# A change to a kernel

A Trainium2 kernel in Tile. Each change is traced through the code before it is run; then its result is given, and at the end why.

## The inputs

From the reference program:

~~~python
D_MODEL = 1024
BATCH = 1
SEQ = 256
DEPTH = 2
D_MIX = D_MODEL
HEAD_DIM = 64
N_Q_HEADS = 8
N_KV_HEADS = 2
GQA_GROUP = N_Q_HEADS // N_KV_HEADS
D_ATTN = N_Q_HEADS * HEAD_DIM
D_KV = N_KV_HEADS * HEAD_DIM
WINDOW = 128
ATT_BLOCK = 128
N_BUCKETS = 32
MAX_DISTANCE = 128
D_CONV = D_MIX // 4
CONV_WIDTH = 3
D_SGU = D_MIX // 4
SGU_GROUPS = 4
SGU_GROUP_DIM = D_SGU // SGU_GROUPS
SGU_CHUNK = 128
IN_SPLITS = (D_ATTN, D_KV, D_KV, D_CONV, D_CONV, D_CONV, D_SGU, D_SGU)
D_IN = D_ATTN + 2 * D_KV + 3 * D_CONV + 2 * D_SGU
PEER_HEADS = 8
PEER_TOPK = 16
N_KEYS = 128
N_EXPERTS = N_KEYS * N_KEYS
PEER_QDIM = 256
PEER_HALF = PEER_QDIM // 2
PEER_TOKEN_BLOCK = 128
EPS = 1e-6
NEG_INF = -1e30
kernel_name = "hybrid_conv_swa_sgu_peer_adaln"
_drawn_inputs = setup_inputs
def setup_inputs(seed: int = 0) -> dict:
    key = jax.random.key(seed)
    ks = jax.random.split(key, 20)
    f32 = jnp.float32
    nrm = lambda k, shape, s: jax.random.normal(k, shape, f32) * s
    return {
        "x": nrm(ks[0], (BATCH, SEQ, D_MODEL), 1.0),
        "c": nrm(ks[1], (BATCH, D_MODEL), 1.0),
        "rel_bias": nrm(ks[2], (N_BUCKETS, N_Q_HEADS), 0.5),
        "w_ada": nrm(ks[3], (DEPTH, D_MODEL, 6 * D_MODEL), 0.5 * D_MODEL ** -0.5),
        "b_ada": nrm(ks[4], (DEPTH, 6 * D_MODEL), 0.02),
        "norm1_g": 1.0 + nrm(ks[5], (DEPTH, D_MODEL), 0.02),
        "norm2_g": 1.0 + nrm(ks[6], (DEPTH, D_MODEL), 0.02),
        "w_in": nrm(ks[7], (DEPTH, D_MODEL, D_IN), D_MODEL ** -0.5),
        "q_norm_g": 1.0 + nrm(ks[8], (DEPTH, HEAD_DIM), 0.02),
        "k_norm_g": 1.0 + nrm(ks[9], (DEPTH, HEAD_DIM), 0.02),
        "attn_sink": nrm(ks[10], (DEPTH, N_Q_HEADS), 0.5),
        "conv_w": nrm(ks[11], (DEPTH, CONV_WIDTH, D_CONV), CONV_WIDTH ** -0.5),
        "sgu_w": nrm(ks[12], (DEPTH, SGU_GROUPS, SGU_CHUNK, SGU_CHUNK), SGU_CHUNK ** -0.5),
        "sgu_b": 1.0 + nrm(ks[13], (DEPTH, SGU_GROUPS, SGU_CHUNK), 0.02),
        "out_norm_g": 1.0 + nrm(ks[14], (DEPTH, D_MIX), 0.02),
        "w_out": nrm(ks[15], (DEPTH, D_MIX, D_MODEL), D_MIX ** -0.5),
        "peer_wq": nrm(ks[16], (DEPTH, D_MODEL, PEER_HEADS * PEER_QDIM), D_MODEL ** -0.5),
        "peer_sub_keys": nrm(ks[17], (DEPTH, PEER_HEADS, 2, N_KEYS, PEER_HALF), PEER_HALF ** -0.5),
        "peer_down": nrm(ks[18], (DEPTH, N_EXPERTS, D_MODEL), D_MODEL ** -0.5),
        "peer_up": nrm(ks[19], (DEPTH, N_EXPERTS, D_MODEL), 0.5 * PEER_HEADS ** -0.5),
    }
def setup_inputs(seed=0):
    import zlib
    import numpy as np
    out = dict(_drawn_inputs(seed))
    spreads = {}
    factors = {'norm1_g': 5.384,
     'norm2_g': 8.0,
     'q_norm_g': 8.0,
     'k_norm_g': 8.0,
     'attn_sink': 8.0,
     'sgu_b': 8.0,
     'out_norm_g': 6.218}
    for name, (base, spread) in spreads.items():
        noise = np.random.default_rng([zlib.crc32(name.encode()), seed]).standard_normal(out[name].shape)
        drawn = base * np.exp(spread * noise) if base else spread * noise
        out[name] = __import__('jax').numpy.asarray(drawn.astype(out[name].dtype))
    for name, factor in factors.items():
        out[name] = (out[name] * factor).astype(out[name].dtype)
    return out
~~~

## The kernel

This version passes the check below. Parts that the changes do not touch are left out, as marked.

~~~python
from collections import deque
from contextlib import ExitStack
import concourse.bass as bass
import concourse.tile as tile
from concourse import mybir
from concourse._compat import with_exitstack
from concourse.masks import make_identity
F32 = mybir.dt.float32
F32R = mybir.dt.float32r
F16 = mybir.dt.float16
U32 = mybir.dt.uint32
AF = mybir.ActivationFunctionType
OP = mybir.AluOpType
AX = mybir.AxisListType
P = 128
DEPTH = 2
S = 256
DC = 8
D = 1024
# ... lines 20 to 29 left out
IN_ORDER = ('q0', 'q1', 'kv', 'sv', 'cc', 'ch', 'cb', 'su')
WHOLE_IN = ((0, 1, 2, 3, 4, 5, 6, 7, 8, 9, 10, 11, 12, 13, 14, 15), (0, 1))
WHOLE_PQ = (0, 1)
WHOLE_OUT = ((4, 5), ())
OUT_ORDER = ((4, 5, 1, 0, 2, 6, 7, 3), (4, 5, 0, 3, 2, 1, 6, 7))
PLAN0 = ((5, 'qk_sums'), (7, 'k_norm lg01'), (8, 'exp sm01'), (9, 'v_tok lg00 sm00'), (10, 'lg10 lg11'), (11, 'pt01 pt00 cz'), (12, 'sm11 inv0 sm10 sg'), (13, 'pt10 pt11 pv0 inv1 ao0'), (14, 'cy as0 gs4 pv1 an0'), (15, 'gn4 mix'), (16, 'ao1 as1 sqrt'), (18, 'an1'), (19, 'gs6'), (20, 'gn6'))
# ... lines 36 to 42 stand in the diff
WHERE_LAG = 3
SETS_LAG = 6
SETS_KNOWN = 22
D_FIRST = 8
DOT_SLOW = 0.3
DOT_RATE = (0.85, 0.92)
# ... lines 49 to 59 stand in the diff
FOLD_LAG = 4
FILL = 1.5
FILL_DOWN = (2.2, 2.1)
FIRST = 6
# ... lines 64 to 70 stand in the diff
    assert off == n and len(out) <= 3
# ... lines 72 to 78 stand in the diff
    work = ctx.enter_context(tc.tile_pool(name="work", bufs=1))
    rest_of = ctx.enter_context(tc.tile_pool(name="rest", bufs=1))
    psum = ctx.enter_context(tc.tile_pool(name="psum", bufs=1, space=bass.MemoryType.PSUM))
    dram = ctx.enter_context(tc.tile_pool(name="dram", bufs=1, space=bass.MemoryType.DRAM))
    ident = consts.tile([P, P], F32, name="ident")
    make_identity(nc, ident)
# ... lines 85 to 91 left out
    nc.vector.scalar_tensor_tensor(centre, bdiag, -1.0 / 64, ident, op0=OP.mult, op1=OP.add)
# ... lines 93 to 110 left out
    pairs = rest_of.tile([P, 2, S - min(DENSE)], F32, name="pairs")
    fold = [rest_of.tile([P, S - t], F32, name=f"fold{n}") for n, t in enumerate(DENSE)]
    for n, t in enumerate(DENSE):
        for off, m in token_sets(S - t):
            nc.vector.tensor_reduce(fold[n][:, off:off + m], ident.rearrange("p (g n) -> p n g", n=m), op=OP.add,
                                    axis=AX.X)
    pair_in = [dram.tile([S - t, 2, P], F32, name=f"pair_in{n}") for n, t in enumerate(DENSE)]
    dot_in = [dram.tile([S - t, D], F32, name=f"dot_in{n}") for n, t in enumerate(DENSE)]
    x_dram = dram.tile([P, DC * S], F32, name="x_dram")
    def region(at, *shape):
        n = 1
        for s in shape:
            n *= s
        v = flat[:, at:at + n]
        if len(shape) == 2:
            v = v.rearrange("p (a b) -> p a b", b=shape[1])
        elif len(shape) == 3:
            v = v.rearrange("p (a b c) -> p a b c", b=shape[1], c=shape[2])
        return v
    X = region(56 * S, DC, S)
# ... lines 131 to 133 left out
    R_HF = region(104 * S, DC, S)
# ... lines 135 to 148 left out
    R_PT = region(76 * S, 6, 4 * P)
    R_VN = region(88 * S, 2, 256)
    R_MX = region(92 * S, 2, S)
    R_H = region(37 * S, DC, S)
    R_QT = region(64 * S, 16, S)
# ... lines 154 to 161 stand in the diff
    R_OH = region(104 * S, 4, S).rearrange("p a b -> p (a b)").bitcast(F16).rearrange(
        "p (h i k) -> p h i k", h=8, i=16)
    R_TE = region(64 * S, 16, S).rearrange("p a b -> p (a b)").bitcast(F16).rearrange(
        "p (b h j i k) -> p b h j i k", b=2, h=8, j=2, i=16)
    R_TS = region(112 * S, 2, 8 * 32)
# ... lines 167 to 169 left out
    jobs = deque()
    ready = deque()
# ... lines 172 to 178 left out
    scale_at = rest_of.tile([P, DC], F32, name="scale_at")
    nc.vector.tensor_scalar(scale_at, vec[:, 0, V_ADA + SC1:V_ADA + SC1 + DC], 1.0, None, op0=OP.add)
    for half in range(2):
        ps = psum.tile([P, 512], F32, name="g", tag="g", bufs=2)
        nc.tensor.matmul(ps, ones[0:1, 0:1].to_broadcast([1, P]), R_C[:, half * 512:(half + 1) * 512],
# ... lines 184 to 189 stand in the diff
        unit = []
        last = []
        open = {}
        seq = []
        later = []
        aside = 0
        asides = deque()
        limits = []
        starts = []
        ring = []
    def dma_ahead(upto):
# ... lines 201 to 207 stand in the diff
                if half == 0:
                    Src.open[unit] = stream.tile([P, 2, D], F32, name="raw", tag="raw", bufs=UNITS)
                raw = Src.open[unit][:, half, :]
            if kind == "pair":
                pass
            elif len(src.shape) == 3 and kind in ("whole", "second"):
                raw_to = Src.open[unit]
                if kind == "second":
# ... lines 216 to 218 left out
            else:
                nc.sync.dma_start(raw, src)
            raws[Src.loaded] = raw
            Src.loaded += 1
    fills = deque(), deque()
    def run_fill(budget):
        Src.credit = min(budget, Src.credit + budget)
        while (fills[0] or fills[1]) and Src.credit > 0:
            cost, fn = (fills[1] or fills[0]).popleft()
            fn()
            Src.credit -= cost
    def ada_chunk(layer, col, raw):
        nc.vector.scalar_tensor_tensor(raw, raw, 1.0, cact, op0=OP.mult, op1=OP.mult,
                                            accum_out=mods[layer][:, col:col + 1])
# ... lines 233 to 236 left out
    def ada_end(layer, col, n):
        if (col + 1) % n == 0:
            lo = col + 1 - n
            m = mods[layer][:, lo:lo + n]
            if n == 1 and SC1 <= lo < SC1 + 8:
                nc.vector.tensor_scalar(m, m, scale_at[:, lo - SC1:lo - SC1 + 1],
                                        vec[:, layer, V_N1 + lo - SC1:V_N1 + lo - SC1 + 1], op0=OP.add, op1=OP.mult)
                return
            nc.vector.tensor_add(m, m, vec[:, layer, V_ADA + lo:V_ADA + lo + n])
            if lo // 8 in (SC1 // 8, SC2 // 8):
                at = lo % 8 + (V_N1 if lo // 8 == SC1 // 8 else V_N2)
                nc.vector.scalar_tensor_tensor(m, m, 1.0, vec[:, layer, at:at + n], op0=OP.add, op1=OP.mult)
# ... lines 249 to 251 left out
    def load_more(k):
        while Src.loaded < min([len(Src.seq)] + Src.limits) and (
                Src.unit[Src.loaded] is None or before(Src.loaded) <= Src.ring[k + 1] - 2):
            dma_ahead(Src.loaded + 1)
    def cast_step(late=None):
# ... lines 257 to 260 left out
        while Src.later and before(Src.later[0][0]) <= Src.ring[k + 1] - 1 - QUEUE_LAG:
            nc.scalar.dma_start(*Src.later.pop(0)[1:])
        kind, _, arg = Src.seq[k]
        raw = raws.pop(k)
        Src.cast += 1
        if kind == "aside":
            Src.asides.append((k, lambda: ada_chunk(arg[0], arg[1], raw)))
        elif kind == "ada":
            ada_chunk(arg[0], arg[1], raw)
        elif kind == "first":
            pass
# ... lines 272 to 279 stand in the diff
                else:
                    nc.vector.scalar_tensor_tensor(lo, raw, arg, hi.bitcast(F32), op0=OP.mult,
                                                   op1=OP.subtract)
            with tc.high_priority(offset=AHEAD):
                if arg is None:
                    nc.scalar.copy(hi, raw)
                else:
                    nc.scalar.activation(hi, raw, AF.Copy, scale=arg)
                if late is None:
                    low()
                else:
                    late.append(low)
            ready.append((hi, lo))
        load_more(k)
        return True
    def run_aside(least=4):
        if Src.asides and Src.asides[0][0] <= Src.cast - least:
            Src.asides.popleft()[1]()
    def run_late(late):
        while late:
            late.pop(0)()
    def next_chunk(ahead=2, late=None):
        while len(ready) < 1 + ahead and cast_step(late):
            pass
        return ready.popleft()
    def ada(layer, groups, kind="ada"):
        return [(kind, w_ada[layer, p], (layer, p)) for g in groups for p in range(8 * g, 8 * g + 8)]
    def mix(a, b, first=0, last=None):
        last = len(a) if last is None else last
# ... lines 309 to 315 left out
    def mats(src, layer, n, kind="mat"):
        return [(kind, src[layer, p], None) for p in range(n)]
    seq = []
    for layer in range(DEPTH):
# ... lines 320 to 330 left out
        dn, un = ([("pair", None, None) if n % 2 else ("second" if n % 4 == 0 else "whole", w[layer, n // 2], None)
                   for n in range(128)] for w in (down, up))
        for n, at in enumerate(AHEAD_AT):
            c = AHEAD_FIRST + n
            dn[c] = ("early", down[layer, c // 2, :, c % 2, :], region(at * S, D))
        aside = ada(1, [0, 1, 2, 3, 4] if layer + 1 < DEPTH else [5], "aside")
        for n, at in reversed(tuple(enumerate(ASIDES_AT[layer]))):
            dn.insert(at, aside[n])
        if layer + 1 < DEPTH:
            un = mix(un, aside[len(ASIDES_AT[layer]):], *ASIDES_UP)
        Src.starts.append(len(seq))
        seq += dn + un
    Src.seq = seq
    for t in seq:
        Src.ring.append(Src.ring[-1] + was if Src.ring else 0)
        was = t[0] not in ("early", "aside", "first")
    Src.ring.append(Src.ring[-1] + was)
    for n, t in enumerate(seq):
        if t[0] in ("early", "aside", "first"):
# ... lines 350 to 359 left out
    def products(dst, w, cols, k, start, stop, **kw):
        hi, lo = w
        if lo is None:
            nc.tensor.matmul(dst, hi[:, cols], k[0], start=start, stop=stop, **kw)
            return
        nc.tensor.matmul(dst, hi[:, cols], k[0], start=start, stop=False, **kw)
        nc.tensor.matmul(dst, lo[:, cols], k[0], start=False, stop=False, **kw)
        nc.tensor.matmul(dst, hi[:, cols], k[1], start=False, stop=stop, **kw)
    def part(w, whole, d):
        return (whole[:, d, :],) if w[1] is None else (hh[:, 0, d, :S], hh[:, 1, d, :S])
# ... lines 370 to 373 left out
    def bank(tag, bufs):
        return psum.tile([P, 512], F32, name=tag, tag=tag, bufs=bufs)
    def rstd(dst, ss, n):
        nc.scalar.activation(dst, ss, AF.Sqrt, scale=1.0 / n, bias=eps)
# ... lines 378 to 384 left out
    def preload(func, after):
        nc.scalar.activation(spare, after, func, scale=0.0, bias=eps)
    def updates(acc, mod, g):
        return [lambda d=d: nc.vector.scalar_tensor_tensor(
            X[:, d, :], acc[d // 2][:, (d % 2) * S:(d % 2 + 1) * S], mod[:, g + d:g + d + 1], X[:, d, :],
            op0=OP.mult, op1=OP.add) for d in range(DC)]
# ... lines 391 to 394 left out
    def inv_rms(ss):
        r = work.tile([P, 2], F32, name="rn", tag="rn", bufs=2)
        rstd(r, ss[:, :2], D)
        return spread(r)[:, :S]
    def scaled(dst, mod, sc, sh, rs, d):
        nc.vector.scalar_tensor_tensor(R_H[:, d, :], X[:, d, :], mod[:, sc + d:sc + d + 1], rs,
                                       op0=OP.mult, op1=OP.mult)
        nc.scalar.activation(dst, R_H[:, d, :], AF.Identity, bias=mod[:, sh + d:sh + d + 1])
    def first_norm():
# ... lines 404 to 408 left out
        def step(d):
            for _ in range(3):
                cast_step()
            scaled(R_HF[:, d, :], mods[0], SC1, SH1, rs, d)
        return step
    def bridge(layer, sc, sh, update, late):
        mod = mods[layer]
        w = [next_chunk(ahead=0)[0] for _ in range(2)]
        ps = [bank("ch", 2) for _ in range(2)]
# ... lines 418 to 430 left out
        for d in range(DC):
            update[d]()
        for d in range(DC):
            nc.scalar.activation(R_U[:, d, :S], X[:, d, :], AF.Copy, scale=mod[:, sc + d:sc + d + 1])
# ... lines 435 to 440 left out
        run_late(late)
# ... lines 442 to 445 left out
        r = work.tile([P, 2], F32, name="rn", tag="rn", bufs=2)
        rstd(r, ss[:, :2], D)
# ... lines 448 to 451 left out
        shift = work.tile([P, 2], F32, name="shift", tag="shift", bufs=2)
# ... lines 453 to 459 left out
        def scale(d):
# ... lines 461 to 466 left out
        def second_pair(dst):
            w = [next_chunk(ahead=0), next_chunk(ahead=0)]
            scale(0)
            make(0)
            make(1)
            for d in range(DC):
                if d % 2 == 0 and d + 2 < DC:
                    scale(d + 2)
                    make(d + 2)
                    make(d + 3)
                if d == 4:
                    cast_step(late)
# ... lines 479 to 482 left out
            run_late(late)
# ... lines 484 to 491 left out
    def tables(layer, after=None):
        if after is not None:
# ... lines 494 to 496 left out
        q.dma_start(R_BIAS, rel_bias)
        q.dma_start(R_SW, sgu_w[layer])
        q.dma_start(R_SB, sgu_b[layer])
        return lambda: tables_rest(layer)
    def tables_rest(layer):
# ... lines 502 to 504 left out
        qg = work.tile([P, 1], F32, name="qg", tag="qg", bufs=1)
        nc.vector.tensor_scalar(qg, vec[:, layer, V_QG:V_QG + 1], 0.125, None, op0=OP.mult)
        return qg
# ... lines 508 to 512 left out
    def mixing(layer, qg, update=None, late=None):
        mod = mods[layer]
        def first_q(y, shift):
            b = work.tile([P, 2], F32, name="sq", tag="sq", bufs=1)
            nc.vector.tensor_scalar(b, shift, qg, None, op0=OP.mult)
            for j in range(2):
                nc.scalar.activation(R_P[:, j, :], y[:, j, :], AF.Identity, scale=qg, bias=b[:, j:j + 1])
                nc.scalar.activation(R_SQ[:, j, :], y[:, j, :], AF.Square, bias=shift[:, j:j + 1])
        def evac(n, ps):
            pair = GROUPS.index(IN_ORDER[n])
            if pair < 2:
                nc.scalar.activation(R_P[:, 2 * pair:2 * pair + 2, :].rearrange("p a b -> p (a b)"), ps,
                                     AF.Copy, scale=qg)
                nc.scalar.activation(R_SQ[:, 2 * pair:2 * pair + 2, :].rearrange("p a b -> p (a b)"), ps,
                                     AF.Square)
            else:
                nc.scalar.activation(R_P[:, 2 * pair:2 * pair + 2, :].rearrange("p a b -> p (a b)"), ps,
                                     AF.Copy)
                if pair == 2:
                    nc.scalar.activation(R_SQ[:, 4, :], ps[:, :S], AF.Square)
        rq = work.tile([P, 20], F32, name="rq", tag="rq", bufs=1)
        def qk_sums():
            ss = bank("g", 2)
            for b in range(2):
                for c in range(5):
                    at = (b * 4 + c) * 2 if c < 4 else 16 + 2 * b
                    nc.tensor.matmul(ss[:, at:at + 2], R_SQ[:, c, b * P:(b + 1) * P], bdiag[:, 0:128:64],
                                     start=True, stop=True)
            rstd(rq, ss[:, :20], 64)
        def k_norm():
# ... lines 543 to 548 left out
            nc.vector.scalar_tensor_tensor(R_KN[:, 0, :], R_P[:, 4, :], vec[:, layer, V_KG:V_KG + 1],
                                           ps[:, :S], op0=OP.mult, op1=OP.mult)
# ... lines 551 to 556 left out
        ms = [work.tile([P, 4, 8], F32, name=f"m{b}", tag=f"m{b}", bufs=1) for b in range(2)]
        sink = vec[:, layer, V_SINK:V_SINK + 8]
        def logits(b, kv):
            w = P if b == 0 else S
            per = 512 // w
            rows = slice(64 * kv, 64 * kv + 64)
            for c0 in range(0, 4, per):
                ps = bank("acc", 4)
                for c in range(c0, c0 + per):
                    nc.tensor.matmul(ps[:, (c - c0) * w:(c - c0 + 1) * w],
                                     R_P[rows, c, b * P:(b + 1) * P], R_KN[rows, 0, :w],
                                     start=True, stop=True)
                for c in range(c0, c0 + per):
                    h, at = 4 * kv + c, (b * 4 + c) * 2 + kv
                    nc.vector.scalar_tensor_tensor(ls[b][:, h, :], ps[:, (c - c0) * w:(c - c0 + 1) * w],
                                                   rq[:, at:at + 1], R_BIAS[:, h, S - w:],
                                                   op0=OP.mult, op1=OP.add)
        def softmax(b, kv):
            m, hs = ms[b], slice(4 * kv, 4 * kv + 4)
            nc.vector.tensor_reduce(m[:, 0, hs], ls[b][:, hs, :], op=OP.max, axis=AX.X)
            nc.vector.tensor_tensor(m[:, 0, hs], m[:, 0, hs], sink[:, hs], op=OP.max)
            nc.vector.tensor_scalar(m[:, 1, hs], m[:, 0, hs], -1.0, None, op0=OP.mult)
            nc.vector.tensor_sub(m[:, 2, hs], sink[:, hs], m[:, 0, hs])
            for h in range(4 * kv, 4 * kv + 4):
                nc.scalar.activation(ls[b][:, h, :], ls[b][:, h, :], AF.Exp, bias=m[:, 1, h:h + 1],
                                     accum_out=m[:, 3, h:h + 1])
# ... lines 583 to 585 left out
        def p_trans(b, kv):
            for sb in range(b + 1):
# ... lines 588 to 591 left out
                at = kv if b == 0 else 2 + 2 * sb + kv
                nc.scalar.copy(R_PT[:, at, :], ps)
        pvs = {}
        def pv(b, kv):
            if kv == 0:
                pvs[b] = bank("acc", 4)
            rows = slice(64 * kv, 64 * kv + 64)
            for sb in range(b + 1):
                at = kv if b == 0 else 2 + 2 * sb + kv
# ... lines 601 to 624 left out
        def whole_norm(chunks, t, r):
            for c in chunks:
                nc.vector.scalar_tensor_tensor(R_M[:, c, t], R_Y[:, c, t], vec[:, layer, V_OG + c:V_OG + c + 1],
                                               r, op0=OP.mult, op1=OP.mult)
# ... lines 629 to 642 left out
        def sgu_norm():
            ps = bank("g", 2)
            for b in range(2):
                for c in range(2):
                    at = (2 * b + c) * P
                    nc.tensor.matmul(ps[:, at:at + P], R_P[:, 6 + c, b * P:(b + 1) * P], centre,
                                     start=True, stop=True)
            st = work.tile([P, 8], F32, name="st", tag="st", bufs=1)
            vn = R_VN.rearrange("p b (g c) -> p (b g) c", g=4)
            nc.scalar.activation(vn, ps.rearrange("p (g c) -> p g c", g=8), AF.Square)
            nc.vector.tensor_reduce(st, vn, op=OP.add, axis=AX.X)
# ... lines 654 to 656 left out
        def sgu_mix():
            ps = bank("g", 2)
            for c in range(2):
                for b in range(2):
                    at = (2 * c + b) * P
                    for g in range(2):
                        rows = slice(64 * g, 64 * g + 64)
                        nc.tensor.matmul(ps[rows, at:at + P],
# ... lines 665 to 670 left out
        def conv_z():
            nc.vector.tensor_mul(R_Z[:, :, 2:], R_P[:, 8:10, :], R_P[:, 10:12, :])
            for c in range(2):
                wv = lambda j: vec[:, layer, V_CONV + 3 * c + j:V_CONV + 3 * c + j + 1]
                nc.vector.tensor_scalar(R_CV[:, c, :], R_Z[:, c, 0:S], wv(0), None, op0=OP.mult)
                for j in (1, 2):
                    nc.vector.scalar_tensor_tensor(R_CV[:, c, :], R_Z[:, c, j:j + S], wv(j), R_CV[:, c, :],
                                                   op0=OP.mult, op1=OP.add)
        def conv_y():
            nc.vector.tensor_mul(R_Y[:, 4:6, :], R_CV, R_P[:, 12:14, :])
        def group_sums(a):
# ... lines 682 to 687 left out
            r = work.tile([P, 2], F32, name="rg", tag="rg", bufs=2)
# ... lines 689 to 699 left out
        bufs = {}
        def chunk(n):
            if n % 2 == 0:
                bufs[n // 2] = bank("ch", 2)
            chunk_mm(bufs[n // 2][:, (n % 2) * S:(n % 2 + 1) * S], next_chunk())
# ... lines 705 to 724 left out
        plan = {at: names.split() for at, names in (PLAN0, PLAN1)[layer]}
        def run_tasks(at):
            for name in plan.get(at, ()):
                tasks[name]()
        if layer == 0:
# ... lines 730 to 732 left out
            qg = tables(0, R_HF[:, 4, 0:1])()
            for n, ps in enumerate(pss):
                evac(n, ps)
        else:
            first = 4
            outputs, second_pair = bridge(layer, SC1, SH1, update, late)
# ... lines 739 to 744 left out
        for n in range(2, 16):
            if n >= first:
                chunk(n)
                if n % 2 == 1:
                    evac(n // 2, bufs[n // 2])
            run_tasks(n)
        run_tasks(16)
        acc = [bank("acc", 4) for _ in range(4)]
        late = []
        for n, k in enumerate(OUT_ORDER[layer]):
            if n == 4:
                nc.gpsimd.dma_start(R_KEYS, keys[layer])
            if n < 7:
                w = next_chunk()
            else:
# ... lines 760 to 762 left out
                cast_step(late)
# ... lines 764 to 768 left out
        return updates(acc, mod, G1), late
    known = []
    def retrieval(layer, update, late):
        known.clear()
        T = DENSE[layer]
# ... lines 774 to 812 left out
        def ranks():
# ... lines 814 to 822 left out
            nc.vector.tensor_scalar(g, p, 15.5, -8.0, op0=OP.is_gt, op1=OP.mult)
            nc.vector.scalar_tensor_tensor(u, u, 1.0, g, op0=OP.add, op1=OP.mult)
# ... lines 825 to 830 left out
        def times(b, j):
            index = R_TE[:, 1, :, j] if b else narrowed[:, :, j, :, None].to_broadcast([P, 8, 16, 16])
            nc.vector.tensor_tensor(R_OH, R_OH, index, op=OP.mult)
# ... lines 834 to 842 left out
        def gate():
            g = sel[:, 2, :].rearrange("p (h k) -> p h k", h=8)
            nc.vector.tensor_reduce(red[:, :8], g, op=OP.add, axis=AX.X)
            nc.vector.reciprocal(red[:, :8], red[:, :8])
            nc.vector.tensor_mul(g, g, red[:, :8][:, :, None].to_broadcast([P, 8, 16]))
        def choose():
            nc.vector.scalar_tensor_tensor(chosen[:, 0, :], sel[:, 1, :], float(P), sel[:, 0, :], op0=OP.mult,
                                           op1=OP.add)
            nc.vector.tensor_copy(chosen[:, 1, :], sel[:, 2, :])
        def to_picks(b):
# ... lines 853 to 856 left out
            at = picks[:, b * P // 4:(b + 1) * P // 4]
            g = ps[:, 2 * P:3 * P]
            high = R_HIGH[:, b, :]
            nc.scalar.activation(high, g, AF.Copy, scale=GATE_SCALE)
            nc.scalar.copy(parts[:, 0, t], high)
            nc.scalar.copy(at[:, :, 1, :], ps[:, P:2 * P].rearrange("p (g t) -> p g t", t=4))
            nc.scalar.copy(at[:, :, 0, :], ps[:, 0:P].rearrange("p (g t) -> p g t", t=4))
            return lambda: nc.vector.scalar_tensor_tensor(parts[:, 1, t], g, GATE_SCALE, high, op0=OP.mult,
                                                          op1=OP.subtract)
        def scores(pair):
            ps = bank("g", 2)
            for b in range(2):
                for j in range(2):
                    hp = 2 * pair + j
                    at = (2 * b + j) * P
                    nc.tensor.matmul(ps[:, at:at + P], R_QT[:, hp, b * P:(b + 1) * P],
# ... lines 873 to 877 left out
        outputs, second_pair = bridge(layer, SC2, SH2, update, late)
# ... lines 879 to 885 left out
        preload(AF.Gelu, R_H[:, DC - 1, 0:1])
# ... lines 887 to 889 left out
        Src.limits = [Src.starts[layer] + AHEAD_FIRST + n for n in (9, 12)]
# ... lines 891 to 898 left out
        def rest():
            scores(7)
            Src.limits.pop(0)
# ... lines 902 to 924 left out
    def experts(layer, rest):
        T = DENSE[layer]
        TS = S - T
        SETS = token_sets(TS)
        NG = T // 4
        acts = flat[:, :P * T].rearrange("p (i t) -> p i t", t=T)
# ... lines 931 to 941 stand in the diff
        def release(row):
            if not any(row is r for r in retired):
                free.append(row)
        def dot_rows():
            for half in range(2):
                ps = bank("g", 2)
                for d in range(4):
                    nc.tensor.transpose(ps[:TS, d * P:(d + 1) * P], R_HX[:, 4 * half + d, T:], ident)
                nc.scalar.copy(R_DROW[:TS, half * 512:(half + 1) * 512], ps[:TS, :])
        def dot_spread(s):
            off, n = SETS[s]
            for h in range(P // n):
                nc.gpsimd.dma_start(R_DX[s][h * n:(h + 1) * n, :], R_DROW[off:off + n, :])
        def spread_picks(s):
            off, n = SETS[s]
            for h in range(P // n):
                nc.gpsimd.dma_start(pairs[h * n:(h + 1) * n, :, off:off + n],
                                    chosen[T - P + off:T - P + off + n, :, h * n:(h + 1) * n])
        def spread_rest():
            nc.gpsimd.dma_start(pair_in[layer], chosen[T - P:, :, :])
            nc.gpsimd.dma_start(dot_in[layer], R_DROW[:TS, :])
            for s in range(1, len(SETS)):
                off, n = SETS[s]
                for c in range(2):
                    src = pair_in[layer][off:off + n, c, :].rearrange("t (h k) -> h t k", k=n)
                    nc.gpsimd.dma_start(pairs[:, c, off:off + n], src)
                src = dot_in[layer][off:off + n, :]
                src = bass.AP(tensor=src.tensor, offset=src.offset, ap=[[0, P // n]] + list(src.ap))
                nc.gpsimd.dma_start(R_DX[s], src)
        def where(s):
# ... lines 972 to 1008 stand in the diff
            vals = picks[:, g].rearrange("p k (a b) -> p (k a) b", b=2)
            nc.vector.tensor_tensor(both, iota2[:, None, :, :].to_broadcast([P, 4, P, 2]),
                                    vals[:, :, None, :].to_broadcast([P, 4, P, 2]), op=OP.is_equal)
        def factors(g):
            tile4 = R_ON[g % 2]
# ... lines 1014 to 1017 left out
            for i in range(2):
                nc.scalar.activation(og[0][:, 0, i, :], oh[:, 0, i, :], AF.Copy,
                                     scale=parts[:, 0, t + i:t + i + 1])
                nc.scalar.activation(og[1][:, 0, i, :], oh[:, 0, i, :], AF.Copy,
                                     scale=parts[:, 1, t + i:t + i + 1])
                nc.scalar.activation(og[0][:, 1, i, :], oh[:, 1, i, :], AF.Copy,
                                     scale=parts[:, 0, t + 2 + i:t + 3 + i])
                nc.scalar.activation(og[1][:, 1, i, :], oh[:, 1, i, :], AF.Copy,
                                     scale=parts[:, 1, t + 2 + i:t + 3 + i])
            onehots[g] = on, og
        def gate_mm(g):
            on, og = onehots.pop(g)
# ... lines 1030 to 1036 left out
        def gate_use(g, ps, done):
            v = ps.rearrange("p (t i) -> p i t", t=4)
            a = acts[:, :, 4 * g:4 * g + 4]
            if done < 128:
                nc.scalar.activation(a[:, done:], v[:, done:], AF.Copy, scale=1.0 / GATE_SCALE)
            if done:
                nc.vector.scalar_tensor_tensor(a[:, :done], a[:, :done], 1.0 / GATE_SCALE, v[:, :done],
                                               op0=OP.mult, op1=OP.mult)
        def gelu(pair, ps, tdone):
            i = 2 * pair
            v = ps.rearrange("p (i t) -> p i t", i=2)
            if tdone < T:
                nc.scalar.activation(acts[:, i:i + 2, tdone:], v[:, :, tdone:T], AF.Gelu)
            if tdone:
                tmp = region(120 * S + pair % 2 * 2 * T, 2, T)
                nc.scalar.activation(tmp[:, :, :tdone], v[:, :, :tdone], AF.Gelu)
                return tmp
            return None
        def act_use(pair, tmp, tdone):
            if tmp is not None:
# ... lines 1057 to 1068 stand in the diff
            def folds(d):
                for s, (off, n) in enumerate(SETS):
                    at = (d % 2) * S + T + off
                    nc.tensor.matmul(acc[d // 2][:, at:at + n], R_SUM[s][:, d * P:(d + 1) * P], fold[layer][:, off:off + n],
                                     start=False, stop=True, skip_group_check=True)
            free.extend(SLOTS_UP)
# ... lines 1075 to 1086 stand in the diff
                        run_aside(1)
                if i == 127 and layer + 1 < DEPTH:
                    cast_step()
                    cast_step(late)
                for d in range(DC):
                    add(i, d, u)
                    if i == 127 and d >= FOLD_LAG:
                        folds(d - FOLD_LAG)
                if i == 120 and layer + 1 < DEPTH:
                    preload(AF.Sqrt, acts[:, i, 0:1])
                if i == 64 * S // T + 5:
                    nc.sync.dma_start(X.rearrange("p a b -> p (a b)"), x_dram)
                if i == 56 * S // T + 4 and layer + 1 < DEPTH:
                    others = tables(layer + 1)
                if i == 124 and layer + 1 < DEPTH:
                    qg = others()
            for d in range(DC - FOLD_LAG, DC):
                folds(d)
# ... lines 1105 to 1111 stand in the diff
        shown = 0
        gdone = 0
        made = 0
        make = False
        compared = []
        waiting = []
        pend = deque()
        start = None
        for i in range(128):
# ... lines 1121 to 1123 left out
            chunk_mm(ps[:, j * S:(j + 1) * S], next_chunk(), T, R_HX)
            while waiting:
                g, gp = waiting.pop(0)
                gate_use(g, gp, 2 * pair)
                gdone = g + 1
            if j == 1:
                tdone = 4 * gdone
                pend.append((pair, gelu(pair, ps, tdone), tdone))
                if len(pend) > 1:
                    act_use(*pend.popleft())
            while compared:
                factors(compared.pop(0))
# ... lines 1136 to 1139 left out
            make = False
            if i == 0:
                for n in range(min(FIRST_LOWER, len(fills[0]))):
                    fills[0].popleft()[1]()
                rest()
            if i == 2:
# ... lines 1146 to 1152 stand in the diff
                known_to[0] = SETS[0][1]
                fetch()
            if start is None:
                run_fill(FILL_DOWN[layer] if begin is None else FILL_DOWN[layer] - 1.2 * DOT_SLOW)
            if known:
                known_at.append((i + PICKS_LAG, known.pop()))
                if begin is None:
                    begin = i
                    spread_picks(0)
            while lower and lower[0][0] <= i:
                lower.pop(0)[1]()
            while known_at and known_at[0][0] <= i:
                lower.append((i + LOWER_LAG, known_at.pop(0)[1]()))
                shown += 1
            if start is None and shown == 2 and not lower:
# ... lines 1168 to 1173 left out
                free.extend(SLOTS_OPEN)
            elif start is not None and i >= start + FLUSH:
                want = min(NG, -(-NG * (i - FLUSH + 1 - start) // (G_LAST - FLUSH - start)))
                if want < NG and i % 2:
                    want = sent
                while sent < want and not waiting:
                    waiting.append((sent, gate_mm(sent)))
                    sent += 1
                    make = True
            if not retired and begin is not None and len(fills[0]) <= RETIRE:
                retired.extend(passing)
# ... lines 1185 to 1195 stand in the diff
                    spread_rest()
# ... lines 1197 to 1216 stand in the diff
            act_use(*pend.popleft())
        while waiting:
# ... lines 1219 to 1228 stand in the diff
    manual = ExitStack()
    update, late, qg = None, None, None
    for layer in range(DEPTH):
        hh = split_halves()
        update, late = mixing(layer, qg, update, late)
        rest = retrieval(layer, update, late)
        update, late, qg = experts(layer, rest)
    for d in range(DC):
        update[d]()
        if d in OUT_AT:
            at = max([0] + [n + 1 for n in OUT_AT if n < d])
            nc.sync.dma_start(out[:, at:d + 1, :], X[:, at:d + 1, :])
    manual.close()
def _t5_buckets():
    import numpy as np
    n = np.arange(256)
    large = np.floor(np.log(np.maximum(n, 1) / 16.0) / np.log(128 / 16.0) * 16 + 1e-9).astype(np.int64) + 16
    return np.where(n < 16, n, np.minimum(large, 31))
def kernel(**inputs):
    import numpy as np
# ... lines 1249 to 1251 left out
    a = {k: np.asarray(v) for k, v in inputs.items()}
    L = DEPTH
    def cols(v):
        return v.reshape(v.shape[0], -1, P).transpose(0, 2, 1)
    q_perm = np.concatenate([np.arange(64) + 64 * h for c in range(4) for h in (c, c + 4)])
    out_perm = np.concatenate([q_perm, np.arange(512, 1024)])
    sv = np.arange(1792, 2048)
    su = np.arange(1536, 1792)
    cb, cc, ch = (np.arange(768 + 256 * i, 1024 + 256 * i) for i in range(3))
    groups = dict(zip(GROUPS, (q_perm[:256], q_perm[256:], np.arange(512, 768), sv, cc, ch, cb, su)))
    in_perm = np.concatenate([groups[g] for g in IN_ORDER])
    def tiles(w):
        k, n = w.shape[1:]
        return np.ascontiguousarray(
            w.reshape(L, DC, P, n // P, P).transpose(0, 3, 2, 1, 4)).reshape(L, n // P, P, D)
    og = a["out_norm_g"][:, out_perm]
    conv = a["conv_w"].reshape(L, 3, 2, P).transpose(0, 3, 2, 1).reshape(L, P, 6)
    qg = np.concatenate([a["q_norm_g"]] * 2, axis=1)[:, :, None]
    kg = np.concatenate([a["k_norm_g"]] * 2, axis=1)[:, :, None]
    sink = np.broadcast_to(a["attn_sink"][:, None, :], (L, P, 8))
    vec = np.concatenate([cols(a["b_ada"]), cols(a["norm1_g"]), cols(a["norm2_g"]), cols(og), sink, conv,
                          qg, kg], axis=2).transpose(1, 0, 2)
    dist = np.arange(P)[:, None] + P - np.arange(256)[None, :]
    inside = (dist >= 0) & (dist < P)
    bias = a["rel_bias"][_t5_buckets()[np.clip(dist, 0, 255)]].transpose(0, 2, 1)
    bias = np.where(inside[:, None, :], bias, np.float32(-1e30))
    sb = a["sgu_b"].reshape(L, 2, 2, 1, P)
    sb = np.broadcast_to(sb, (L, 2, 2, 64, P)).transpose(0, 2, 3, 1, 4).reshape(L, P, 2, P)
    def pairs(w):
        return w.reshape(L, P // 2, 2, P, D).transpose(0, 1, 3, 2, 4)
    w_in = tiles(a["w_in"][:, :, in_perm])
    up_rows = a["peer_up"].reshape(L, P, P, D).transpose(0, 2, 1, 3)
    arrays = {
        "x_t": a["x"][0].T.reshape(DC, P, S).transpose(1, 0, 2),
        "c": a["c"],
        "vec": vec,
        "w_ada": a["w_ada"].transpose(0, 2, 1).reshape(L, 48, P, D),
        "w_first": w_in[0, :FIRST].reshape(FIRST, P, DC, P).transpose(2, 1, 0, 3).reshape(DC, P, FIRST * P),
        "w_in": w_in,
        "w_out": a["w_out"][:, out_perm, :].reshape(L, DC, P, D),
# ... lines 1292 to 1300 stand in the diff
    }
    arrays = {"in_" + k: np.ascontiguousarray(v) for k, v in arrays.items()}
    nc = _bacc.Bacc("TRN2", target_bir_lowering=False, num_devices=1,
                     dynamic_dma_scratch_size=4096)
    args = [nc.dram_tensor(k, v.shape, mybir.dt.from_np(v.dtype), kind="ExternalInput").ap()
            for k, v in arrays.items()]
    args.append(nc.dram_tensor("out_t", (P, DC, S), F32, kind="ExternalOutput").ap())
# ... lines 1308 to 1311 left out
    return np.ascontiguousarray(y.transpose(1, 0, 2).reshape(D, S).T)[None]
~~~

## The check

Each version is built for the chip and then run in the instruction-level simulator with its race detector on. The run must end, and the outputs must be finite and agree with the reference within bounds. A version can fail by a data race, a semaphore race, a deadlock, NaN or inf, wrong values, a read of memory that it has not written, or a refusal by the build. The simulator fills memory that was never written with NaN and refuses most reads of bytes that still belong to an earlier tile. Tile gives a tile its slot at its first write; tiles of one tag take their slots in the order in which the code first writes them, while other ready work may be reordered; a deadlock over slots is found when the kernel is built. The race detector takes semaphore waits and drains, with what follows from them, as order. Queue order serves between TensorE's matmuls and transposes, except in the row-tile case below; on another engine it does not order a compute instruction's write after an earlier compute instruction's read, whatever the distance. It also counts as data races, when nothing orders them, two engines on one PSUM bank and 32-partition quadrant, reads included; two matmuls from different row tiles of one tiling mode into one bank and quadrant; and two Pool instructions in which different Q7 cores both read or both write the same 16 partitions, the cores being counted from each operand's start partition. A wait on an engine's compute instruction covers its earlier compute instructions. Most reads of SBUF or PSUM bytes last written under another tensor's name are refused, padding included.

## Change 1, to the kernel above

~~~diff
--- before.py
+++ after.py
@@ -36,7 +36,7 @@
 PLAN1 = ((5, 'qk_sums k_norm'), (6, 'v_tok'), (7, 'lg10 exp'), (8, 'lg01 lg00 sm00'), (10, 'lg11'), (11, 'sm01 cz'), (12, 'sg'), (13, 'pt00 pt01 sm10 pv0'), (14, 'inv0 ao0 cy pt10'), (15, 'sm11 pt11 inv1 gs4 pv1 as0 ao1 gn4 mix'), (16, 'as1 an0'), (17, 'an1 sqrt'), (20, 'gs6 gn6'))
 G_LAST = 124
 OUT_AT = (3, 5, 6, 7)
-DENSE = (168, 160)
+DENSE = (160, 156)
 QUEUE_LAG = 4
 PICKS_LAG = 2
 LOWER_LAG = 1
@@ -49,11 +49,12 @@
 DOT_FAST = 1.6
 RETIRE = 9
 AHEAD_AT = (12, 16, 36, 40, 44, 48, 52, 56, 60, 64, 68, 100, 28, 32)
-KEPT = 100
+PASSING = ((36, 40), (44, 48), (52, 56), (60, 64), (28, 32))
+SPARE = (1, 2)
 FLUSH = 6
 FIRST_LOWER = 1
 AHEAD_FIRST = 4
-ASIDES_AT = ((20,) * 6 + tuple(range(46, 125, 5)), (20,) * 6 + (60, 72))
+ASIDES_AT = ((20,) * 4 + tuple(range(50, 122, 4)), (20, 20, 60, 60, 80, 80, 100, 100))
 ASIDES_UP = (4, 100)
 F_FIRST = 4
 F_LAST = 124
@@ -64,7 +65,7 @@
 SUMS_AT = 5
 def token_sets(n):
     out, off = [], 0
-    for m in (64, 32, 16, 8):
+    for m in (64, 32, 16, 8, 4):
         if n & m:
             out.append((off, m))
             off += m
@@ -72,7 +73,7 @@
     return out
 @with_exitstack
 def hybrid_trunk(ctx: ExitStack, tc: tile.TileContext, x_in, c_in, vec_in, w_ada, w_first, w_in, w_out, w_pq,
-                 keys, down, down_rows, up, up_rows, rel_bias, sgu_w, sgu_b, out):
+                 keys, down, up, expert_rows, rel_bias, sgu_w, sgu_b, out):
     nc = tc.nc
     consts = ctx.enter_context(tc.tile_pool(name="consts", bufs=1))
     stream = ctx.enter_context(tc.tile_pool(name="stream", bufs=1))
@@ -154,8 +155,8 @@
     R_ON = [region(at * S, D).bitcast(F16).rearrange("p (k c) -> p k c", k=4) for at in (112, 116)]
     assert max(DENSE) * P <= 88 * S
     R_HX = region(88 * S, DC, S)
-    SLOTS_OPEN = [region(at * S, D) for at in (96, 104)]
-    SLOTS_UP = [region(at * S, D) for at in (88, 92, 112, 116)]
+    SLOTS_OPEN = [region(at * S, 2, D) for at in (96, 104)]
+    SLOTS_UP = [region(at * S, 2, D) for at in (88, 112)]
     R_S = region(20 * S, 2, 16, P)
     R_KEYS = region(96 * S, 16, P)
     R_CAND = region(96 * S, 8, 80)
@@ -184,6 +185,7 @@
                          start=True, stop=True)
         nc.scalar.activation(cact[:, half * 512:(half + 1) * 512], ps, AF.Silu)
     class Src:
+        side = None
         credit = 0.0
         loaded = 0
         cast = 0
@@ -201,7 +203,9 @@
         while Src.loaded < min(upto, len(Src.seq)):
             kind, src, raw = Src.seq[Src.loaded]
             if kind == "aside":
-                raw = stream.tile([P, D], F32, name="aside", tag=("hi", "lo")[Src.aside % 2], bufs=3)
+                if Src.aside % 2 == 0:
+                    Src.side = stream.tile([P, 2, D], F32, name="aside", tag="split", bufs=3)
+                raw = Src.side[:, Src.aside % 2, :]
                 Src.aside += 1
             elif kind not in ("early", "first"):
                 unit, half = Src.unit[Src.loaded]
@@ -272,8 +276,8 @@
         elif kind in ("whole", "early", "second", "pair"):
             ready.append((raw, None))
         else:
-            hi = stream.tile([P, D], F32R, name="hi", tag="hi", bufs=3)
-            lo = stream.tile([P, D], F32R, name="lo", tag="lo", bufs=3)
+            split = stream.tile([P, 2, D], F32R, name="split", tag="split", bufs=3)
+            hi, lo = split[:, 0, :], split[:, 1, :]
             def low():
                 if arg is None:
                     nc.vector.tensor_sub(lo, raw, hi.bitcast(F32))
@@ -931,11 +935,16 @@
         R_WHERE, R_DOTS = (region(127 * S, 2, TS)[:, n, :] for n in range(2))
         onehots = {}
         spots = work.tile([P, 4, D], F32, name="spots", tag="hh", bufs=1)
-        R_DX = R_SUM = [spots[:, n, :] for n in range(len(SETS))]
+        R_DX = [spots[:, n, :] for n in range(len(SETS))]
+        R_SUM = [spots[:, n, :] for n in range(len(SETS), 4)]
         R_DROW = spots[:, 3, :]
-        beyond = [region(at * S, D) for at in (80, 84) if at * S >= P * T]
+        spare_rows = [stream.tile([P, 2, D], F32, name="row", tag="split", bufs=3) for _ in range(SPARE[layer])]
+        if len(R_SUM) < len(SETS):
+            sums_at = spare_rows.pop()
+            R_SUM = [sums_at[:, 0, :], R_SUM[-1], sums_at[:, 1, :]]
+        assert P * T <= 80 * S
         passing = []
-        free = deque([spots[:, n, :] for n in range(len(SETS), 3)] + [region(108 * S, D)] + beyond)
+        free = deque([region(80 * S, 2, D)] + spare_rows)
         held = {}
         known_to = [0]
         retired = []
@@ -972,37 +981,34 @@
             off, n = SETS[s]
             nc.vector.tensor_scalar(R_WHERE[:, off:off + n].bitcast(U32), pairs[:, 0, off:off + n],
                                     float(layer * P * P), None, op0=OP.add)
-        quota = [2]
+        quota = [1]
         def fetch():
-            while free and len(held) < min(2 * TS, known_to[0]) and quota[0] > 0:
+            while free and len(held) < min(TS, known_to[0]) and quota[0] > 0:
                 quota[0] -= 1
-                n = len(held)
-                k = n % TS
-                held[n] = free.popleft()
+                k = len(held)
+                held[k] = free.popleft()
                 nc.gpsimd.indirect_dma_start(
-                    out=held[n], out_offset=None, in_=rows if n >= TS else down_rows[:, :],
+                    out=held[k].rearrange("p a b -> p (a b)"), out_offset=None, in_=expert_rows[:, :],
                     in_offset=bass.IndirectOffsetOnAxis(ap=R_WHERE[:, k:k + 1].bitcast(U32), axis=0))
         def which(k):
             s = [off <= k < off + n for off, n in SETS].index(True)
             return s, k == SETS[s][0]
         def dot(k):
-            row = held[k]
-            nc.vector.scalar_tensor_tensor(row, row, 1.0, R_DX[which(k)[0]], op0=OP.mult, op1=OP.mult,
-                                           accum_out=R_DOTS[:, k:k + 1])
-            release(row)
-            fetch()
-        def dot_acts(lo, hi):
-            nc.scalar.activation(R_DOTS[:, lo:hi], R_DOTS[:, lo:hi], AF.Gelu)
-            nc.vector.tensor_mul(R_DOTS[:, lo:hi], R_DOTS[:, lo:hi], pairs[:, 1, lo:hi])
+            row, w = held[k][:, 0, :], R_DOTS[:, k:k + 1]
+            nc.vector.scalar_tensor_tensor(row, row, 1.0, R_DX[which(k)[0]], op0=OP.mult, op1=OP.mult, accum_out=w)
+            nc.scalar.activation(w, w, AF.Gelu)
+            nc.scalar.activation(w, w, AF.Copy, scale=pairs[:, 1, k:k + 1])
         def add_row(k):
-            row, w = held[TS + k], R_DOTS[:, k:k + 1]
+            row, w = held[k][:, 1, :], R_DOTS[:, k:k + 1]
             s, first = which(k)
             if first:
                 nc.vector.tensor_scalar(R_SUM[s], row, w, None, op0=OP.mult)
             else:
                 nc.vector.scalar_tensor_tensor(R_SUM[s], row, w, R_SUM[s], op0=OP.mult, op1=OP.add)
-            free.append(row)
+            release(held[k])
             fetch()
+        def step(n):
+            (add_row if n % 2 else dot)(n // 2)
         def compare(g):
             tile4 = R_ON[g % 2]
             both = tile4[:, 0:2].rearrange("p k (a n b) -> p (k a) n b", a=2, b=2)
@@ -1057,12 +1063,10 @@
                 i = 2 * pair
                 a = acts[:, i:i + 2, :tdone]
                 nc.vector.tensor_mul(a, a, tmp[:, :, :tdone])
-        rows = up_rows[:, :]
-        def combine(layer, late, dotted):
+        def combine(layer, late, done):
             qg = None
-            jobs = [(0, k) for k in range(dotted, TS)] + [(1, k) for k in range(TS)]
+            begun = done
             acc = [bank("acc", 4) for _ in range(DC // 2)]
-            added = 0
             def add(i, d, u):
                 nc.tensor.matmul(acc[d // 2][:, (d % 2) * S:(d % 2) * S + T], u[:, d * P:(d + 1) * P], acts[:, i, :],
                                  start=i == 0 and d % 2 == 0, stop=False, skip_group_check=True)
@@ -1075,12 +1079,9 @@
             fetch()
             for i in range(128):
                 u = next_chunk()[0]
-                while added < min(len(jobs), -(-len(jobs) * (i - F_FIRST + 1) // (F_LAST - F_FIRST))):
-                    kind, k = jobs[added]
-                    (add_row if kind else dot)(k)
-                    added += 1
-                    if not kind and k == TS - 1:
-                        dot_acts(dotted, TS)
+                while done < min(2 * TS, begun - (begun - 2 * TS) * (i - F_FIRST + 1) // (F_LAST - F_FIRST)):
+                    step(done)
+                    done += 1
                 run_aside()
                 if i == 126:
                     while Src.asides:
@@ -1105,7 +1106,7 @@
             return updates(acc, mods[layer], G2), qg
         manual.enter_context(tc.manual_schedule())
         begin = None
-        dotted = 0
+        done = 0
         due = 0.0
         known_at = []
         lower = []
@@ -1146,7 +1147,7 @@
                 dot_rows()
             if i == 4:
                 dot_spread(0)
-            quota[0] = 2 if start is None else 2 * TS
+            quota[0] = 1 if start is None else TS
             fetch()
             if begin is not None and i == begin + WHERE_LAG:
                 where(0)
@@ -1185,11 +1186,10 @@
                 for row in [row for row in free if any(row is r for r in passing)]:
                     free.remove(row)
             n = i - AHEAD_FIRST
-            if 0 <= n < len(AHEAD_AT) and AHEAD_AT[n] >= 28:
+            if 1 <= n < len(AHEAD_AT) and AHEAD_AT[n - 1:n + 1] in PASSING:
                 assert not retired
-                free.append(region(AHEAD_AT[n] * S, D))
-                if AHEAD_AT[n] != KEPT:
-                    passing.append(free[-1])
+                free.append(region(AHEAD_AT[n - 1] * S, 2, D))
+                passing.append(free[-1])
                 fetch()
             if begin is not None:
                 if i == begin + SETS_LAG:
@@ -1197,20 +1197,17 @@
                 if i == begin + SETS_KNOWN:
                     for s in range(1, len(SETS)):
                         where(s)
-                    known_to[0] = 2 * TS
-                    free.append(R_DROW)
+                    known_to[0] = TS
                     fetch()
                 if i >= begin + D_FIRST:
                     due += DOT_RATE[layer] if start is not None else DOT_SLOW if fills[0] else DOT_FAST
                 if start is not None and i < start + FLUSH:
-                    left = [k for k in held if k >= dotted and any(held[k] is r for r in passing)]
-                    due = max(due, min(max(left) + 1, dotted + 2) if left else 0)
-                    assert not left or i < start + FLUSH - 1 or max(left) < due
-                while dotted < min(TS, int(due), len(held)):
-                    dot(dotted)
-                    dotted += 1
-                    if dotted == TS:
-                        dot_acts(0, TS)
+                    left = [k for k in held if 2 * k + 1 >= done and any(held[k] is r for r in passing)]
+                    due = max(due, min(2 * max(left) + 2, done + 2) if left else 0)
+                    assert not left or i < start + FLUSH - 1 or 2 * max(left) + 1 < due
+                while done < min(2 * TS, int(due), 2 * len(held)):
+                    step(done)
+                    done += 1
             if start is not None and i % 4 == 3:
                 run_aside()
         while pend:
@@ -1219,10 +1216,8 @@
             g, gp = waiting.pop(0)
             gate_use(g, gp, 128)
         assert made == sent == NG
-        if dotted < TS:
-            dot_acts(0, dotted)
         late = []
-        update, qg = combine(layer, late, dotted)
+        update, qg = combine(layer, late, done)
         return update, late, qg
     def split_halves():
         return work.tile([P, 2, DC, S], F32R, name="hh", tag="hh", bufs=1)
@@ -1292,9 +1287,9 @@
         "w_pq": tiles(a["peer_wq"]),
         "keys": a["peer_sub_keys"].transpose(0, 4, 1, 2, 3).reshape(L, P, 16, P),
         "down": pairs(a["peer_down"].reshape(L, P, P, DC, P).transpose(0, 2, 4, 3, 1).reshape(L, P, P, D)),
-        "down_rows": a["peer_down"].reshape(L, P, P, D).transpose(0, 2, 1, 3).reshape(L * P * P, D),
         "up": pairs(up_rows),
-        "up_rows": up_rows.reshape(L * P * P, D),
+        "expert_rows": np.stack([a["peer_down"].reshape(L, P, P, D).transpose(0, 2, 1, 3), up_rows],
+                                axis=3).reshape(L * P * P, 2 * D),
         "rel_bias": bias,
         "sgu_w": a["sgu_w"].transpose(0, 3, 1, 2),
         "sgu_b": sb,
~~~

### Trace

1. Hunks in order.
- `DENSE` (160, 156): T, TS, SETS, sizes of `pairs`, `fold`, `pair_in`, `dot_in`.
- `KEPT` replaced by `PASSING`, `SPARE`; new `ASIDES_AT`.
- `token_sets` gains m = 4; signature takes `expert_rows`.
- `SLOTS_OPEN`, `SLOTS_UP` become [P, 2, D] regions.
- `Src.side`: two asides share one tile of tag "split", bufs=3.
- `hi`/`lo` are halves of one "split" tile.
- `R_SUM` separate from `R_DX`; `spare_rows` of tag "split"; new `free`.
- `fetch` gathers 2D-wide rows; `dot` applies Gelu and gate per column; `add_row`, `step`.
- `combine` and the down loop pace `step`; `passing` built from pairs; `free.append(R_DROW)` removed.
- Host stacks down and up rows.

2. Sets. Layer 0: TS = 96, SETS (0,64), (64,32). Layer 1: TS = 100 = 64+32+4, three sets, `off == n` holds. `pairs` is 100 wide; `region(127*S, 2, TS)` is 200 ≤ 256 floats. `T - P` = 32 and 28. 160·128 = 20480 = 80·256, so `P * T <= 80 * S` holds with equality. T % 4 = 0 in both layers. The set of 4 in `spread_rest`: `"t (h k) -> h t k"` gives [32, 4, 4] against a [128, 4] destination, the `dot_in` broadcast [32, 4, D]; both put partition h·4+t on token t, matching `fold` ("p (g n)", n=4). Element counts agree.

3. Regions in units of S; a (2, D) region spans 8. `SLOTS_OPEN` 96–104 and 104–112, the second taking the former `region(108*S, D)`. `SLOTS_UP` 88–96 and 112–120, below `tmp` at 120. `region(80*S, 2, D)` covers 80–88 and is in `free` from i = 0. The passing code had it only for layer 1 (80·256 ≥ 128·160), both halves. It overlaps `R_PT` (76–88), finished in `mixing`; `R_QT`/`R_TE` end at 80. Nothing is fetched before `known_to[0]` is set at `begin + WHERE_LAG`. All are views of `flat`, one name, so Tile tracks the accesses.

4. `PASSING`: n = 3, 5, 7, 9, 13 give (36,40), (44,48), (52,56), (60,64), (28,32), appended at i = 7, 9, 11, 13, 17, after both early chunks (c = i−1, i) are consumed by `chunk_mm`. (64,68), (68,100) do not match. Does acts overwrite a held row? Before `start`, `tdone` is 0 and `gelu` writes acts rows: region 28·256 = 7168 floats is row 44.8 in layer 0, 45.9 in layer 1, reached near i = 45. `retired` is set when `len(fills[0]) <= RETIRE`, and `release(held[k])` then drops passing rows. A row fetched before retiring now stays held until step 2k+1; the flush forces `due` two steps per trip over seven trips, 14 steps, with up to five passing rows plus others in `held`. The assert checks this at build. The values of `begin` and `start` depend on left-out lines.

5. Values. `expert_rows` row index l·P·P + j·P + i, the same order as both former arrays; half 0 down, half 1 up. `dot(k)` writes w by `accum_out`, ScalarE applies Gelu and Copy with the pointer scale `pairs[:, 1, k]`, an fp32 [P,1] operand written by `spread_picks(0)` or `spread_rest`. `add_row(k)` follows as step 2k+1. `combine` pacing: begun + ceil((2TS − begun)(i−3)/120) reaches 2TS at i = 123, before `folds` at 127. Is `held[k]` present at `step(2k)` in `combine`? `quota` is TS after `start`, and `add_row(k−1)` releases and fetches first, so it is.

6. `R_SUM`, layer 0: spots[2], spots[3]; spots[3] is `R_DROW`. The first write to `R_SUM[1]` is `add_row(64)`, which needs `known_to[0] = TS` at `begin + SETS_KNOWN`; the last readers of `R_DROW` are `dot_spread(0)` at i = 4 and `spread_rest` at `begin + 6`, traced earlier on the same tile. Layer 1: `R_SUM` has one entry, so `sums_at` is the second spare, leaving one spare in `free`; `R_SUM[1]` is again `R_DROW`, same argument.

7. Slots of "split". Six [P, D] slots become three [P, 2, D]: 24 KiB per partition either way. Layer 0 holds one spare through the experts phase. `aside` has 40 entries; `ASIDES_AT[0]` has 4 + 18 = 22 (50…118), 18 go to the up loop. With one spare live, two slots serve four asides at position 20: exactly enough. Layer 1 holds two tiles, one slot for asides in pairs at 20, 60, 80, 100.

8. Does first-write order within the tag lock? Spares are created at the start of `experts` and first written later. Layer 1's `sums_at` is first written by `add_row(0)`, after `begin + D_FIRST`; the spare at its first `fetch`, second in `free`, at `begin + 3` or just after. The aside pair at 20 is written by `dma_ahead` around i ≈ 16–20 and read by `run_aside` only once `start is not None`, two calls, four trips apart. Three tiles fill three slots. The pair at 60 needs the slot of the pair at 20, freed at about `start` + 8 trips; both reads are traced before the load provided `start` is below roughly 45. The pairs at 80 and 100 follow 20 trips after, with five `run_aside` calls between for two chunks each.

9. Layer 0 counts. Four asides at 20 hold both free slots until `start`. The aside inserted at 50 opens a third aside tile, loaded some chunks ahead by `load_more` (`UNITS` is left out), around i ≈ 44–48. It needs the first aside tile read: two `run_aside` calls, by about `start` + 8. The passing code held six asides in six slots with the seventh at 46, needing one call; `start` therefore lay before about i = 40, consistent with the acts bound of step 4. The new code needs two calls and has four more trips: matched. Afterwards loads come every 4 chunks and reads every 4 trips, with a backlog of about four chunks. Four chunks fit two tiles only when aligned: loading aside 2m needs aside 2m−3 read. With loads at L+4(j−4) and reads at R+4j, j = 4 needs read 1, R+4 ≤ L; j = 6 needs read 3, R+12 ≤ L+8: the same margin on every trip, so no drift.

10. End of layer 0. At i = 127 `cast_step()` and `cast_step(late)` cast the next layer's first chunks; if kind "mat", each takes a "split" tile, whose `low` may be deferred to `late`. Asides are drained at i = 126, and the spare is last read by an `add_row` at i ≤ 123, so all three slots can free without waiting on later work. 40 asides is even, so layer 1's first aside opens a new tile. In `mixing`, three live (hi, lo) pairs need three tiles, as `ahead=2` implies.

11. ScalarE neighbours: the new Gelu shares the table of `gelu`; after `preload(AF.Sqrt)` at i = 120 a further Gelu can still run before i = 123. The Trainium skill, "ScalarE: Activation LUTs", states that the compiler back end places a table load before each activation needing one, so this costs time only. The chain VectorE → ScalarE → ScalarE → VectorE on w is read-after-write inside one tile, with Tile generating the semaphores. The removed `dot_acts` carried only its own waits.

12. Weighing. No fault is shown by the printed lines. The riskiest new point is the zero-slack "split" tag: the aside load at 50 in layer 0 waiting on a slot, closed by `if start is not None and i % 4 == 3: run_aside()` if `start` comes early enough, as the passing constants indicate. A slot deadlock at build is the first alternative, the flush assert of step 4 the second. A pass is forecast.

Verdict before the run: it passes the check (chance of passing: 62 in 100).

### Result

The version passed the check.

## Why change 1 passed

A near version deadlocked:

~~~text
DeadlockException: Deadlock detected!
Tile aside_9056 (needed by I-9057, InstDMACopy from kernel.py::224) is waiting for a slot of tag 'split' of pool 'stream' (bufs=3); all of that tag's slots are held by aside_8684, row_7652, row_7653.
Tile ch_9249 (needed by I-9253, InstMatmult from kernel.py::367) is waiting for a slot of tag 'ch' (without tag= or offset=, a tile's tag is its name) of pool 'psum' (bufs=2); all of that tag's slots are held by ch_9153, ch_9203.
If the tiles on a line above must be live at the same time, raise bufs= for their tag or give some of them another tag.
  line 1303, in kernel: with _tile.TileContext(nc, schedule_with_timeline_sim=True) as tc:
~~~

From that version to this one:

~~~diff
--- before.py
+++ after.py
@@ -55,5 +55,5 @@
 FIRST_LOWER = 1
 AHEAD_FIRST = 4
-ASIDES_AT = ((20,) * 4 + tuple(range(50, 122, 4)), (20,) * 2 + tuple(range(64, 112, 8)))
+ASIDES_AT = ((20,) * 4 + tuple(range(50, 122, 4)), (20, 20, 60, 60, 80, 80, 100, 100))
 ASIDES_UP = (4, 100)
 F_FIRST = 4
~~~

The tightest place is tag "split" (bufs=3) in layer 1. `SPARE[layer]` is 2 there, so two "row" tiles hold two slots and the asides share one. `if Src.aside % 2 == 0` puts two asides in one tile. The rule comes from the code and the message: a new tile waits until both halves of the previous one are read, and `run_aside()` reads one half per trip with `i % 4 == 3`, at least three casts after its own.

The near version placed the asides at 20, 20, 64, 72, 80, 88, 96, 104. The tile opened at 80 needs the half at 72 read, only 8 chunks earlier, while `load_more` issues loads ahead of the cast. The message fits: aside_9056 waits on aside_8684, row_7652 and row_7653. The ids differ by 372 and 'ch' tiles by about 48 per two trips, so about 16 trips, likely 64→80 or 80→96. The waiting `nc.sync.dma_start` likely blocks the weight loads behind it, stalling the 'ch' matmuls that precede the read.

`(20, 20, 60, 60, 80, 80, 100, 100)` loads both halves together. Once `start` is set, both are read within about 11 trips of their cast, and the next tile is at least 20 chunks away. Layer 0 also splits its halves but has two slots. Chip: not run.

The trace in hindsight. Steps 7 and 8 decided it: one slot for layer 1's asides, pairs 20 chunks apart, five `run_aside` calls between.

Step 3 is false in "had it only for layer 1": with T = 168, 84·256 = 21504 ≥ 128·168 = 21504, so layer 0 already had the half at 84.

Steps 4, 8 and 9 rested on left-out lines (`begin`, `start`, `UNITS`); the load times "around i ≈ 16–20" and "around i ≈ 44–48", "below roughly 45" and "before about i = 40" were guesses. The pass settles the flush assert and the slot margins of both layers. Step 12 named layer 0's load at 50 as riskiest, while the near version deadlocked on layer 1's single slot.

To carry over. When two loads are merged into one tile of a tag, or long-lived tiles join that tag, count the slots left. Then check that the read of a tile's last half does not depend on work queued behind the prefetched load that opens the tile needing its slot.
